# A change to a kernel

A Trainium2 kernel in Tile. Each change is traced through the code before it is run; then its result is given, and at the end why.

## The inputs

From the reference program:

~~~python
D_MODEL = 1024
BATCH = 1
SEQ = 2048
DEPTH = 2
N_MIXERS = 2
N_ATTN_LAYERS = (DEPTH + 1) // 2
N_POOL_LAYERS = DEPTH // 2
N_HEADS = 16
QK_NOPE_DIM = 64
QK_ROPE_DIM = 32
V_HEAD_DIM = 64
Q_LORA_RANK = 256
KV_LORA_RANK = 128
ROPE_THETA = 10000.0
Q_BLOCK = 128
POOL_WINDOWS = (2, 4, 8, 16)
N_POOL_GROUPS = 4
POOL_GROUP_DIM = D_MODEL // N_POOL_GROUPS
N_EXPERT_GROUPS = 8
EXPERTS_PER_GROUP = 8
N_EXPERTS = N_EXPERT_GROUPS * EXPERTS_PER_GROUP
TOP_K_IN_GROUP = 2
D_EXPERT = 256
EXPERT_BLOCK = 128
DEEPNORM_ALPHA = (2 * DEPTH) ** 0.25
DEEPNORM_BETA = (8 * DEPTH) ** -0.25
LN_EPS = 1e-5
RMS_EPS = 1e-6
kernel_name = 'mla_pool_hier_moe_deepnorm'
_drawn_inputs = setup_inputs
def setup_inputs(seed: int = 0) -> dict:
    key = jax.random.key(seed)
    ks = jax.random.split(key, 24)
    f32 = jnp.float32
    nrm = lambda k, shape, s: jax.random.normal(k, shape, f32) * s
    LAT = Q_LORA_RANK + KV_LORA_RANK + QK_ROPE_DIM
    return {
        'x': jax.random.normal(ks[0], (BATCH, SEQ, D_MODEL), f32),
        'positions': (jnp.arange(SEQ, dtype=jnp.int32)[None, :]
                      + jax.random.randint(ks[1], (BATCH, 1), 0, 4096, dtype=jnp.int32)),
        'ln_g': 1.0 + nrm(ks[2], (DEPTH, 2, D_MODEL), 0.02),
        'ln_b': nrm(ks[3], (DEPTH, 2, D_MODEL), 0.02),
        'mla_w_in': nrm(ks[4], (N_ATTN_LAYERS, D_MODEL, LAT), D_MODEL ** -0.5),
        'mla_q_norm': 1.0 + nrm(ks[5], (N_ATTN_LAYERS, Q_LORA_RANK), 0.02),
        'mla_w_uq': nrm(ks[6], (N_ATTN_LAYERS, Q_LORA_RANK, N_HEADS * (QK_NOPE_DIM + QK_ROPE_DIM)), Q_LORA_RANK ** -0.5),
        'mla_kv_norm': 1.0 + nrm(ks[7], (N_ATTN_LAYERS, KV_LORA_RANK), 0.02),
        'mla_w_ukv': nrm(ks[8], (N_ATTN_LAYERS, KV_LORA_RANK, N_HEADS * (QK_NOPE_DIM + V_HEAD_DIM)), KV_LORA_RANK ** -0.5),
        'mla_w_o': nrm(ks[9], (N_ATTN_LAYERS, N_HEADS * V_HEAD_DIM, D_MODEL), (N_HEADS * V_HEAD_DIM) ** -0.5 * DEEPNORM_BETA),
        'pool_w': nrm(ks[10], (N_POOL_LAYERS, N_POOL_GROUPS, POOL_GROUP_DIM, POOL_GROUP_DIM), POOL_GROUP_DIM ** -0.5 * DEEPNORM_BETA),
        'pool_b': nrm(ks[11], (N_POOL_LAYERS, D_MODEL), 0.02),
        'pool_scale': 1.0 + nrm(ks[12], (N_POOL_LAYERS, D_MODEL), 0.1),
        'moe_w_grp': nrm(ks[13], (DEPTH, D_MODEL, N_EXPERT_GROUPS), D_MODEL ** -0.5),
        'moe_b_grp': nrm(ks[14], (DEPTH, N_EXPERT_GROUPS), 0.01),
        'moe_w_exp': nrm(ks[15], (DEPTH, D_MODEL, N_EXPERTS), D_MODEL ** -0.5),
        'moe_b_exp': nrm(ks[16], (DEPTH, N_EXPERTS), 0.01),
        'moe_w1': nrm(ks[17], (DEPTH, N_EXPERTS, D_MODEL, D_EXPERT), D_MODEL ** -0.5),
        'moe_w3': nrm(ks[18], (DEPTH, N_EXPERTS, D_MODEL, D_EXPERT), D_MODEL ** -0.5),
        'moe_w2': nrm(ks[19], (DEPTH, N_EXPERTS, D_EXPERT, D_MODEL), D_EXPERT ** -0.5 * DEEPNORM_BETA),
    }
def setup_inputs(seed=0):
    import zlib
    import numpy as np
    out = dict(_drawn_inputs(seed))
    spreads = {}
    factors = {'mla_q_norm': 8.0,
     'mla_kv_norm': 8.0,
     'pool_b': 3.723,
     'moe_b_grp': 7.327,
     'moe_b_exp': 26.989}
    for name, (base, spread) in spreads.items():
        noise = np.random.default_rng([zlib.crc32(name.encode()), seed]).standard_normal(out[name].shape)
        drawn = base * np.exp(spread * noise) if base else spread * noise
        out[name] = __import__('jax').numpy.asarray(drawn.astype(out[name].dtype))
    for name, factor in factors.items():
        out[name] = (out[name] * factor).astype(out[name].dtype)
    return out
~~~

## The kernel

This version passes the check below. Parts that the changes do not touch are left out, as marked.

~~~python
import math
from contextlib import ExitStack
import numpy as np
import concourse.bass as bass
import concourse.tile as tile
from concourse import mybir
F32 = mybir.dt.float32
F32R = mybir.dt.float32r
BF16 = mybir.dt.bfloat16
I32 = mybir.dt.int32
U32 = mybir.dt.uint32
AF = mybir.ActivationFunctionType
ALU = mybir.AluOpType
AX = mybir.AxisListType
PSUM = bass.MemoryType.PSUM
DRAM = bass.MemoryType.DRAM
P = 128
S = 2048
D = 1024
NT = S // P
ND = D // P
NE = 64
# ... lines 23 to 28 stand in the diff
NBIG = 3
BIG_AT = 22
TABLE_AT = (20, 28, 36)
NBUF = 4
FAR = 8192
NWO = 5
LATE = -4
# ... lines 36 to 42 stand in the diff
NF = F // P
EMPTY = 1.0e6
H = 16
DN = 64
DR = 32
# ... lines 48 to 50 left out
LAT = QL + KL + DR
DQ = DN + DR
TB = 512
NB = S // TB
SCALE = DQ ** -0.5
RMS_EPS = 1e-6
LN_EPS = 1e-5
# ... lines 58 to 63 stand in the diff
    nc = tc.nc
    c = Consts()
    c.ident = pool.tile([P, P], F32, name="ident")
    nc.gpsimd.memset(c.ident, 1.0)
    nc.gpsimd.affine_select(c.ident, c.ident, pattern=[[-1, P]], compare_op=ALU.is_equal, fill=0.0,
                            base=0, channel_multiplier=1)
    c.ones = pool.tile([P, P], F32, name="ones")
    nc.gpsimd.memset(c.ones, 1.0)
    c.onesb = pool.tile([P, P], BF16, name="onesb")
    nc.gpsimd.memset(c.onesb, 1.0)
    c.trib = pool.tile([P, P], BF16, name="trib")
    nc.gpsimd.affine_select(c.trib, c.onesb, pattern=[[1, P]], compare_op=ALU.is_gt, fill=0.0,
                            base=0, channel_multiplier=-1)
# ... lines 77 to 88 stand in the diff
                            base=-HP, channel_multiplier=1)
    nc.gpsimd.affine_select(c.swap[:, HP:], c.ones[0:SL - HP, HP:], pattern=[[-1, HP]], compare_op=ALU.is_equal, fill=0.0,
                            base=0, channel_multiplier=1)
    c.iotai = pool.tile([P, P], I32, name="iotai")
    nc.gpsimd.iota(c.iotai, pattern=[[1, P]], base=0, channel_multiplier=0)
# ... lines 94 to 96 left out
    nc.gpsimd.iota(c.toki, pattern=[[P, NT]], base=1, channel_multiplier=1)
    c.tok1 = pool.tile([P, NT], F32, name="tok1")
    nc.vector.tensor_copy(c.tok1, c.toki)
    c.half = pool.tile([P, 2], F32, name="half")
    nc.vector.tensor_scalar(c.half[:, 0:1], c.tok1[:, 0:1], HP + 0.5, None, op0=ALU.is_lt)
    nc.vector.tensor_scalar(c.half[:, 1:2], c.tok1[:, 0:1], HP + 0.5, None, op0=ALU.is_gt)
    c.row = pool.tile([P, 1], F32, name="row")
    nc.vector.tensor_scalar(c.row, c.half[:, 1:2], float(-HP), -1.0, op0=ALU.mult, op1=ALU.add)
    nc.vector.tensor_tensor(c.row, c.row, c.tok1[:, 0:1], op=ALU.add)
    return c
def run_slots(starts):
    starts = {k: list(v) for k, v in starts.items()}
    active = []
    slot = min(starts)
# ... lines 111 to 121 left out
def split(nc, hi, lo, src, lo_engine=None):
    nc.scalar.copy(hi, src)
    (lo_engine or nc.vector).tensor_tensor(lo, src, hi.bitcast(F32), op=ALU.subtract)
# ... lines 125 to 139 left out
def rope_tables(tc, pool, w, positions, freq, cs):
# ... lines 141 to 146 left out
    def stages():
# ... lines 148 to 178 left out
        for j in range(P // DR):
            rows = slice(j * DR, (j + 1) * DR)
# ... lines 181 to 184 left out
def projections(tc, c, I, QN, QR, K, KR, V, CS, after):
    nc = tc.nc
    with ExitStack() as ctx, ExitStack() as ctxa:
        pa = ctxa.enter_context(tc.tile_pool(name="pj0", bufs=2, reuse_waits="tile"))
        psa = ctxa.enter_context(tc.tile_pool(name="pj_ps0", bufs=2, space=PSUM, reuse_waits="tile"))
        p1 = ctx.enter_context(tc.tile_pool(name="pj1", bufs=1, side="right", reuse_waits="tile"))
        p2 = ctx.enter_context(tc.tile_pool(name="pj2", bufs=2, side="right", reuse_waits="tile"))
        ps = ctx.enter_context(tc.tile_pool(name="pj_ps", bufs=2, side="right", space=PSUM, reuse_waits="tile"))
        xr = {}
        def load_x(t):
            xr[t] = pa.tile([P, ND, 256], F32, name="xr")
            for j in range(2 if t == 0 else 1):
                sl = slice(j * P, (j + 1) * P) if t == 0 else slice(0, 256)
# ... lines 198 to 201 left out
        def wsplit(wt, ap, lo_engine=None, width=1024):
            rows = max(1, width // wt[0].shape[2])
# ... lines 204 to 220 left out
        def latents(t):
# ... lines 222 to 224 left out
            yield from wait_stages(4)
# ... lines 226 to 228 left out
            for h in range(2):
                hs = slice(4 * h, 4 * h + 4)
# ... lines 231 to 248 left out
            ln = pa.tile([P, LAT], F32, name="ln")
# ... lines 250 to 272 left out
            pt = ps.tile([P, TB], F32, name="pt", bufs=4)
# ... lines 274 to 318 left out
                pv = ps.tile([P, TB], F32, name="pt", bufs=4)
# ... lines 320 to 347 left out
        base = 4 + 4 * 3 + 17
# ... lines 349 to 362 left out
class Router:
    def __init__(self, tc, c, pool, work, psum, psum1, w_grp, b_grp, w_exp, b_exp, tag):
        nc = tc.nc
        self.tc, self.nc, self.c = tc, nc, c
        self.work, self.psum = work, psum
        self.wr = pool.tile([P, ND, NG + NE], F32, name="wr")
        nc.sync.dma_start(self.wr[:, :, 0:NG], w_grp.rearrange("(k p) g -> p k g", p=P))
        nc.sync.dma_start(self.wr[:, :, NG:], w_exp.rearrange("(k p) g -> p k g", p=P))
        self.br = pool.tile([P, NG + NE], F32, name="br")
        nc.scalar.dma_start(self.br[:, 0:NG], b_grp.partition_broadcast(P))
        nc.scalar.dma_start(self.br[:, NG:], b_exp.partition_broadcast(P))
        self.ohsum = pool.tile([P, NE], BF16, name=f"ohsum{tag}")
        nc.gpsimd.memset(self.ohsum, 0.0)
        self.exp_ = pool.tile([P, NT, 2], F32, name=f"rexp{tag}")
        self.pos = pool.tile([P, NT, 2], F32, name=f"rpos{tag}")
        self.val = pool.tile([P, NT, 2, 2], F32, name=f"rval{tag}")
        for k in range(2):
            nc.gpsimd.tensor_scalar(self.val[:, :, k, 0], c.tok1, 1.0, float(k * S), op0=ALU.mult, op1=ALU.add)
        self.ptab = psum1.tile([P, P], F32, name="ptab")
        self.perm = pool.tile([P, 2, NE], F32, name=f"perm{tag}")
        self.order = pool.tile([1, NE], I32, name=f"order{tag}")
        self.big = pool.tile([P, NBIG], F32, name=f"big{tag}")
        self.arranged = False
    def tile(self, t, xT):
# ... lines 387 to 419 left out
        nc.vector.tensor_scalar(g8, gf, float(NJ), None, op0=ALU.mult)
# ... lines 421 to 426 left out
        ps = w.tile([P, 1], F32, name="ps", bufs=4)
        nc.scalar.activation(pe, em[:, 0:2], AF.Exp, bias=nem, accum_out=ps)
        den = w.tile([P, 1], F32, name="den", bufs=4)
        nc.vector.tensor_tensor(den, ps, gs, op=ALU.mult)
# ... lines 431 to 460 left out
    def arrange(self, twice):
# ... lines 462 to 469 left out
        above = w.tile([P, 2, NE], F32, name="ov", bufs=2)[:, 0]
        nc.vector.tensor_scalar(above, every, mine, None, op0=ALU.is_gt)
        rank = w.tile([P, 1], F32, name="erank", bufs=1)
        nc.vector.tensor_reduce(rank, above, axis=AX.X, op=ALU.add)
        late = w.tile([P, 1], F32, name="late", bufs=1)
        nc.vector.tensor_scalar(late, rank, NP - 0.5, None, op0=ALU.is_gt)
        col = w.tile([P, 1], F32, name="ecol", bufs=1)
        nc.vector.tensor_scalar(col, rank, -2.0, float(NE + NP - 1), op0=ALU.mult, op1=ALU.add)
        nc.vector.scalar_tensor_tensor(col, col, late, rank, op0=ALU.mult, op1=ALU.add)
        for v in range(2):
            nc.vector.tensor_scalar(self.perm[:, v, :], c.iota[:, 0:NE], col, c.half[:, v:v + 1], op0=ALU.is_equal, op1=ALU.mult)
# ... lines 481 to 484 left out
        nc.vector.tensor_copy(self.order, po[0:1, 0:NE])
        nc.vector.tensor_copy(self.big, po[:, 0:NBIG])
        self.arranged = True
    def finish(self, pool, tag):
        nc, c, w = self.nc, self.c, self.work
        val = w.tile([P, 2, NP], F32, name="fval", bufs=1)
        nc.gpsimd.memset(val, 0.0)
        flat = w.tile([P, P], F32, name="ohp", bufs=2)
        nc.vector.tensor_copy(flat, self.ptab)
        pt = self.psum.tile([P, 2, NE], F32, name="plog")
        nc.tensor.matmul(pt, flat, self.perm.rearrange("p v e -> p (v e)"), start=True, stop=True)
# ... lines 496 to 517 stand in the diff
        nc.vector.tensor_copy(v, val)
        val = v
    em = w.tile([P, n], F32, name="sre", bufs=1)
    nc.vector.tensor_scalar(em, val, 0.5, EMPTY, op0=ALU.is_lt, op1=ALU.mult)
    d = w.tile([P, n], F32, name="srd", bufs=1)
    nc.vector.scalar_tensor_tensor(d, val, -1.0, em, op0=ALU.add, op1=ALU.add)
    hi = w.tile([P, n], F32, name="srh", bufs=1)
    nc.vector.tensor_scalar(hi, d, S - 0.5, float(-S), op0=ALU.is_gt, op1=ALU.mult)
    isrc = pool.tile([P, n], I32, name=f"isrc{tag}")
    nc.vector.tensor_tensor(isrc, d, hi, op=ALU.add)
    idst = pool.tile([P, n], I32, name=f"idst{tag}")
    nc.vector.tensor_copy(idst, d)
    return isrc, idst
class Attention:
    def __init__(self, tc, c, QN, QR, K, KR, V, M, R, OT):
        self.tc, self.nc, self.c = tc, tc.nc, c
        self.QN, self.QR, self.K, self.KR, self.V, self.M, self.R, self.OT = QN, QR, K, KR, V, M, R, OT
        self.kt, self.vs, self.qs, self.live = {}, {}, {}, {}
        self.ready, self.loaded = set(), set()
        self.order = [(hp, b) for hp in range(H // 2) for b in range(NB)]
        self.ctx = ExitStack()
        self.maxima_of_all = self.all_maxima()
    def pool(self, name, bufs, **kw):
        return self.ctx.enter_context(self.tc.tile_pool(name=name, bufs=bufs, reuse_waits="tile", **kw))
    def begin(self):
# ... lines 543 to 548 left out
        nc.gpsimd.affine_select(self.maskb, self.maskb, pattern=[[-1, P]], compare_op=ALU.is_ge, fill=-1.0e30,
                                base=0, channel_multiplier=1)
        self.maskt = p0.tile([P, P], F32, name="maskt")
        nc.gpsimd.memset(self.maskt, 0.0)
        nc.gpsimd.affine_select(self.maskt, self.maskt, pattern=[[1, P]], compare_op=ALU.is_ge, fill=-1.0e30,
                                base=0, channel_multiplier=-1)
# ... lines 555 to 591 left out
    def maxima(self, hp, b):
# ... lines 593 to 615 left out
        pt = self.psm.tile([P, TB], F32, name="pm", bufs=2)
# ... lines 617 to 629 left out
    def finish(self, hp, b, po, acc):
# ... lines 631 to 662 left out
        queue = nc.scalar if (hp, b) == self.order[-1] else nc.sync
# ... lines 664 to 682 left out
    def apply(self, hp, b, k, pe, c0):
# ... lines 684 to 687 left out
        last = k == 4 * b + 3
# ... lines 689 to 696 left out
    def run(self, wo):
# ... lines 698 to 702 left out
        self.ps = self.pool("at_ps", 2, space=PSUM)
# ... lines 704 to 726 left out
        while pending:
            g = self.apply(*pending.pop(0))
            if g:
                active.append(g)
# ... lines 731 to 733 left out
        self.ctx.close()
def normalize(nc, w, z, total):
    nm = w.tile([P, 1], F32, name="lnnm", bufs=4)
    if total.shape[1] == 2:
        nc.vector.tensor_scalar(nm, total[:, 0:1], total[:, 1:2], -1.0 / D, op0=ALU.add, op1=ALU.mult)
    else:
        nc.vector.tensor_scalar(nm, total, -1.0 / D, None, op0=ALU.mult)
    yield
    sq = w.tile([P, D], BF16, name="lnsq", bufs=1)
# ... lines 743 to 745 left out
    nc.vector.tensor_scalar(rs, rs, 1.0 / D, LN_EPS, op0=ALU.mult, op1=ALU.add)
    rsqrt(nc, w, rs)
    nb = w.tile([P, 1], F32, name="lnnb", bufs=4)
    nc.vector.tensor_tensor(nb, nm, rs, op=ALU.mult)
# ... lines 750 to 761 stand in the diff
        nc = self.nc
        yield from normalize(nc, self.work, z, total)
        yield
        nc.gpsimd.tensor_tensor(z, z, self.g, op=ALU.mult)
        yield
        nc.vector.tensor_tensor(dst, z, self.b, op=ALU.add)
def transposed(nc, c, ps, work, x, out):
    xT = work.tile([P, ND, P], F32, name="rxT")
    out.append(xT)
    for half in range(2):
        pt = ps.tile([P, 4, P], F32, name="rpt", bufs=2)
        for j in range(4):
            k = half * 4 + j
            nc.tensor.transpose(pt[:, j, :], x[:, k * P:(k + 1) * P], c.ident)
        yield
        nc.scalar.copy(xT[:, half * 4:half * 4 + 4, :], pt)
class OutWeights:
    def __init__(self, tc, I, pool):
        self.nc, self.w_o = tc.nc, I["w_o"]
        self.parts = [self.pair(pool, k) for k in range(NWO)]
    @staticmethod
    def pair(pool, k):
        return [pool.tile([P, D], F32R, name=f"wo{s}{k}") for s in "HL"]
    def fill(self, k, raw):
        self.nc.sync.dma_start(raw, self.w_o[k * P:(k + 1) * P, :])
        split(self.nc, *self.parts[k], raw)
def output_projection(tc, c, I, wo, OT, X1, rt_pool, prefetch):
    nc = tc.nc
    with ExitStack() as ctx:
        p1 = ctx.enter_context(tc.tile_pool(name="op1", bufs=1, reuse_waits="tile"))
        ps = ctx.enter_context(tc.tile_pool(name="op_ps", bufs=2, space=PSUM, reuse_waits="tile"))
        ps1 = ctx.enter_context(tc.tile_pool(name="op_ps1", bufs=1, space=PSUM, reuse_waits="tile"))
        w = ctx.enter_context(tc.tile_pool(name="op2", bufs=2, reuse_waits="tile"))
        for k in range(NWO, ND):
            wo.parts.append(wo.pair(p1, k))
            wo.fill(k, w.tile([P, D], F32, name="z", bufs=4))
# ... lines 798 to 800 left out
        def token_tile(t):
            sl = slice(t * P, (t + 1) * P)
# ... lines 803 to 809 left out
            for half in range(2):
                pz = ps.tile([P, 512], F32, name="pz", bufs=3)
                hs = slice(half * 512, half * 512 + 512)
# ... lines 813 to 823 left out
            xT = []
            yield from transposed(nc, c, ps1, w, z, xT)
            yield
            yield from rt.tile(t, lambda k: xT[0][:, k, :])
# ... lines 828 to 832 left out
def residual(nc, w, X, Y, sl, out, loads, x=None):
    t0 = sl.start
    ya = w.tile([P, D], F32, name="rya", bufs=6)
    nc.sync.dma_start(ya, Y[sl, :])
    yb = w.tile([P, D], F32, name="ryb")
    loads.append(nc.sync.dma_start(yb, Y[t0 + S:t0 + S + P, :]))
    if x is None:
        x = w.tile([P, D], F32, name="rx")
        nc.sync.dma_start(x, X[sl, :])
    yield
    nc.gpsimd.tensor_tensor(ya, ya, yb, op=ALU.add)
    yield
    total = w.tile([P, 1], F32, name="rtotal", bufs=4)
    nc.vector.scalar_tensor_tensor(ya, x, ALPHA, ya, op0=ALU.mult, op1=ALU.add, accum_out=total)
    out += [ya, total]
class PoolMixer:
    def __init__(self, tc, c, I, pool):
        self.tc, self.c, self.I = tc, c, I
        self.band = [pool.tile([P, 4, P], F32, name=f"band{i}") for i in range(3)]
        self.pw = pool.tile([P, 4, 2, F], F32, name="pw")
        self.ag = pool.tile([P, D], F32, name="ag")
        self.gcol = pool.tile([P, ND], F32, name="gcol")
        self.cpair = pool.tile([P, D], F32R, name="cpair")
        self.csel = pool.tile([P, P], F32R, name="csel")
    def build(self, row, square):
        nc, c, I = self.tc.nc, self.c, self.I
        pw, ag, gcol, cpair = self.pw, self.ag, self.gcol, self.cpair
# ... lines 860 to 866 stand in the diff
            nc.gpsimd.affine_select(same, c.ones, pattern=[[1, P]], compare_op=ALU.is_ge, fill=0.0,
                                    base=0, channel_multiplier=-1)
            nc.gpsimd.affine_select(same, same, pattern=[[-1, P]], compare_op=ALU.is_gt, fill=0.0,
                                    base=win, channel_multiplier=1)
            cnt = square()
            nc.vector.tensor_scalar(cnt, c.iota, 1.0, float(win), op0=ALU.add, op1=ALU.min)
            nc.vector.reciprocal(cnt, cnt)
            nc.vector.tensor_tensor(first, same, cnt, op=ALU.mult)
            nc.vector.tensor_tensor(first, first, c.ident, op=ALU.subtract)
            nc.vector.scalar_tensor_tensor(same, same, 1.0 / win, c.ident, op0=ALU.mult, op1=ALU.subtract)
            nc.gpsimd.memset(before, 1.0 / win)
            nc.gpsimd.affine_select(before, before, pattern=[[-1, P]], compare_op=ALU.is_gt, fill=0.0,
                                    base=win - P, channel_multiplier=1)
        yield
        psc = row()
        nc.scalar.dma_start(psc, I["pool_scale"].partition_broadcast(P))
# ... lines 883 to 888 stand in the diff
                                               pw[:, g, k, :], op0=ALU.mult, op1=ALU.mult)
        yield
        nc.vector.tensor_tensor(const, const, psc, op=ALU.mult)
        lb = row()
        nc.scalar.dma_start(lb, I["ln_b"][0, 1].partition_broadcast(P))
        nc.vector.scalar_tensor_tensor(const, lb, ALPHA, const, op0=ALU.mult, op1=ALU.add)
        nc.scalar.copy(cpair, const)
        nc.vector.tensor_tensor(cpair[HP:], const[HP:], cpair[HP:].bitcast(F32), op=ALU.subtract)
        one = square()
        nc.vector.tensor_tensor(one[:, 0:1], c.ident[:, 0:1], c.ident[:, HP:HP + 1], op=ALU.add)
        nc.vector.tensor_copy(self.csel, one[:, 0:1].broadcast_to([P, P]))
def pool_layer(tc, c, I, mixer, X1, Y, X3, rt_pool, prefetch):
    nc = tc.nc
    with ExitStack() as ctx:
        p1 = ctx.enter_context(tc.tile_pool(name="pl1", bufs=1, reuse_waits="tile"))
        ps = ctx.enter_context(tc.tile_pool(name="pl_ps", bufs=2, space=PSUM, reuse_waits="tile"))
        ps1 = ctx.enter_context(tc.tile_pool(name="pl_ps1", bufs=1, space=PSUM, reuse_waits="tile"))
        w = ctx.enter_context(tc.tile_pool(name="pl2", bufs=2, reuse_waits="tile"))
        band, pw, ag, cpair, csel = mixer.band, mixer.pw, mixer.ag, mixer.cpair, mixer.csel
        x2s, loads = {}, []
        n2 = rt = None
        def token_tile(t):
            sl = slice(t * P, (t + 1) * P)
# ... lines 912 to 920 left out
            for half in range(2):
                pt = ps1.tile([P, 4, P], F32, name="rpt", bufs=2)
# ... lines 923 to 933 left out
            for half in range(2):
                hs = slice(half * 512, half * 512 + 512)
# ... lines 936 to 948 left out
            xT = []
            yield from transposed(nc, c, ps1, w, x3, xT)
            yield
            yield from rt.tile(t, lambda k: xT[0][:, k, :])
# ... lines 953 to 964 left out
class Moe:
    def __init__(self, tc, c, X, Y, w1, w3, w2, wpool, tag):
        self.tc, self.nc, self.c = tc, tc.nc, c
        self.X, self.Y = X, Y
        self.w1, self.w3, self.w2 = w1, w3, w2
        self.wpool, self.tag = wpool, tag
        self.w, self.scat, self.last = {}, [], {}
        pairs = list(range(NBIG, NBIG + BIG_AT)) + list(range(NBIG)) + list(range(NBIG + BIG_AT, NP))
        self.jobs = [(kind, p) for p in pairs for kind in ("xab" if p < NBIG else "ab")]
        self.experts = [p + NP * side for p in pairs for side in range(2)]
    def load(self, number, pool=None):
        nc = self.nc
        e = nc.values_load(number, engines=[mybir.EngineType.SP], min_val=0, max_val=NE - 1,
                           skip_runtime_bounds_check_because="a number of an expert, or 0 past the list's end")
        pool = pool or self.wpool
        w13 = pool.tile([P, ND, 2, F], F32, name="w13")
        nc.sync.dma_start(w13[:, :, 0, :], self.w1[e].rearrange("(k p) f -> p k f", p=P))
        nc.sync.dma_start(w13[:, :, 1, :], self.w3[e].rearrange("(k p) f -> p k f", p=P))
# ... lines 983 to 988 stand in the diff
            bounds_check=S - 1, oob_is_err=False)
        return xg
    def scatter(self, y, idx):
        st = self.nc.gpsimd.indirect_dma_start(
            out=self.Y, out_offset=bass.IndirectOffsetOnAxis(ap=idx, axis=0), in_=y, in_offset=None,
            bounds_check=2 * S - 1, oob_is_err=False)
        for s in self.scat:
            self.tc.declare_no_dep(st.ins, s.ins, reason="every row of the result is written once")
        self.scat.append(st)
    def load_next(self, until, extra):
        i = len(self.w)
        j = self.experts[i]
        self.w[j] = self.load(self.r.order[0:1, j:j + 1], extra if i % NBUF >= 3 and i < until else None)
    def gather_job(self, g):
        kind, p = self.wide[g]
# ... lines 1004 to 1010 stand in the diff
        nc = self.nc
        for half in range(2):
            pt = self.psum.tile([P, 4, P], F32, name="pt", bufs=2)
            for j in range(4):
                k = half * 4 + j
                nc.tensor.transpose(pt[:, j], xg[:, k * P:(k + 1) * P], self.c.ident)
            hi, lo = (t[:, half * 4:half * 4 + 4, 0:P] for t in xT)
            split(nc, hi, lo, pt)
# ... lines 1019 to 1051 stand in the diff
    def down(self, hT, w2, y1=None, yb=None):
        nc = self.nc
        y = self.pool.tile([P, D], F32, name="y", bufs=2) if y1 is None else y1
        for half in range(2):
            hs = slice(half * 512, half * 512 + 512)
            wH, wL = (self.pool.tile([P, NF, 512], F32R, name=f"w2{s}", bufs=2) for s in "HL")
            split(nc, wH, wL, w2[:, :, hs], nc.gpsimd)
            py = self.psum.tile([P, 512], F32, name="py", bufs=2)
            for k in range(NF):
                for a, b in ((0, wH), (1, wH), (0, wL)):
                    nc.tensor.matmul(py, hT[a][:, k, :], b[:, k], start=(k == 0 and b is wH and a == 0),
                                     stop=(k == NF - 1 and b is wL))
            if y1 is None:
# ... lines 1065 to 1071 stand in the diff
            yield
        self.r = rt()
        for i in range(3):
            with self.tc.issue_after(last().ins):
                self.load_next(0, None)
            yield
    def main(self, rt, pool, psum, extra, until, aside):
        self.r, self.pool, self.psum = rt, pool, psum
        nc, r = self.nc, rt
        self.xg = [pool.tile([P, D], F32, name=f"xg{i}", bufs=1) for i in range(3)]
        self.xb = pool.tile([3 * HB, D], F32, name="xb", bufs=1)
        yb = pool.tile([2 * HB, D], F32, name="yb", bufs=1)
        for t in self.xg + [self.xb]:
            nc.gpsimd.memset(t, 0.0)
        self.wide = [j for j in self.jobs if j[0] != "b"]
        self.extra = []
        xT, hT, y1 = {}, {}, None
        def turn(g):
            xT[self.wide[g]] = self.new_xT()
            self.turn(self.xg[g % 3], xT[self.wide[g]])
# ... lines 1092 to 1094 left out
        self.turn_b(self.wide[0][1], xT[self.wide[0]])
        at = -1
        for i, job in enumerate(self.jobs + [None]):
            kind, p = job or (None, None)
            if job and kind != "b":
                g = self.wide.index(job)
            if job:
                e = self.experts.index(p + NP * (kind == "b"))
                while len(self.w) < min(NE, e + (NBUF + 1 if e + NBUF < until else 4)):
                    self.load_next(until, extra)
                if e == until + 1 and at < e:
                    aside = aside()
                at = e
# ... lines 1108 to 1114 stand in the diff
                if after[0] == "a":
                    self.turn_b(after[1], xT[after])
            elif until >= NE:
                aside = aside()
            if i == 0:
                self.counts()
            if i > 0:
                kind0, q = self.jobs[i - 1]
                w2 = self.w[q + NP * (kind0 == "b")][1]
                if kind0 == "x":
                    self.scatter(self.down(hT.pop(i - 1), w2), self.extra[q][2])
# ... lines 1126 to 1137 stand in the diff
                if at > until or not job:
                    next(aside, None)
                if i in TABLE_AT:
                    j = len(self.extra)
                    self.extra.append(self.table(r.big[:, j:j + 1], float(P), j))
    def counts(self):
        nc, c, r, pool = self.nc, self.c, self.r, self.pool
        def col(name, n=1):
            return pool.tile([NE, n], F32, name=name, bufs=1)
        pc = self.psum.tile([P, 2, F], F32, name="ph", bufs=2)
        nc.tensor.matmul(pc[:NE, 0, 0:1], r.ohsum, c.onesb[:, 0:1], start=True, stop=True)
        own = col("cown", 2)
        nc.vector.tensor_copy(own[:, 0:1], pc[:NE, 0, 0:1])
        nc.vector.tensor_copy(own[:, 1:2], c.tok1[:NE, 0:1])
        perm = r.perm[:NE, 0, :]
        other = col("other", NE)
        nc.gpsimd.memset(other[:, 0:NP], 0.0)
        nc.vector.tensor_copy(other[:, NP:], perm[:, 0:NP])
        pc = self.psum.tile([P, 2, F], F32, name="ph", bufs=2)
        nc.tensor.matmul(pc[:NE, 0, 0:2], perm, own, start=True, stop=True)
        nc.tensor.matmul(pc[:NE, 0, 2:3], other, own[:, 0:1], start=True, stop=True)
        cnt = col("cnt", 3)
        nc.vector.tensor_copy(cnt, pc[:NE, 0, 0:3])
        lim, first = col("lim"), col("cfirst")
# ... lines 1162 to 1168 stand in the diff
        nc.vector.tensor_scalar(thr, c.iota[:NE, 0:S // P], float(P), lim, op0=ALU.mult, op1=ALU.add)
        cmp = col("cmp", S // P)
        nc.vector.tensor_scalar(cmp, thr, cnt[:, 0:1], None, op0=ALU.is_lt)
        ov = col("ov1")
        nc.vector.tensor_reduce(ov, cmp, axis=AX.X, op=ALU.add)
        pcum = self.psum.tile([P, 2, F], F32, name="ph", bufs=2)
        nc.tensor.matmul(pcum[:NE, 0, 0:1], c.triinc[:NE, :NE], ov, start=True, stop=True)
        cum = col("cum", 2)
        nc.vector.tensor_copy(cum[:, 1:2], pcum[:NE, 0, 0:1])
        nc.vector.tensor_tensor(cum[:, 0:1], cum[:, 1:2], ov, op=ALU.subtract)
        member, after = col("member", NE), col("after", NE)
        nc.vector.tensor_scalar(member, c.iota[:NE, 0:NE], cum[:, 0:1], None, op0=ALU.is_ge)
        nc.vector.tensor_scalar(after, c.iota[:NE, 0:NE], cum[:, 1:2], None, op0=ALU.is_ge)
        nc.vector.tensor_tensor(member, member, after, op=ALU.subtract)
        first = col("first")
        nc.vector.tensor_scalar(first, cum[:, 0:1], float(-P), lim, op0=ALU.mult, op1=ALU.add)
        vals = col("vals", 2 * NE)
        nc.vector.tensor_scalar(vals[:, 0:NE], member, cnt[:, 1:2], None, op0=ALU.mult)
        nc.vector.tensor_scalar(after, member, float(FAR), float(-FAR), op0=ALU.mult, op1=ALU.add)
        nc.vector.tensor_scalar(vals[:, NE:], member, first, None, op0=ALU.mult)
        pb = self.psum.tile([P, 2, F], F32, name="ph", bufs=2)
# ... lines 1190 to 1204 left out
    def table(self, expert, first, tag):
        nc, c, r, pool = self.nc, self.c, self.r, self.pool
        sel = pool.tile([P, NT * 2], F32, name="sel", bufs=1)
        nc.vector.tensor_scalar(sel, r.exp_.rearrange("p t k -> p (t k)"), expert, None, op0=ALU.is_equal)
        vs = pool.tile([P, NT * 2, 2], F32, name="vs", bufs=1)
        nc.vector.tensor_tensor(vs, r.val.rearrange("p t k v -> p (t k) v"),
# ... lines 1211 to 1213 left out
        pt = self.psum.tile([P, NF, P], F32, name="pt2", bufs=1)
        for i in range(NT * 2):
            oh = pool.tile([P, P], F32, name="ohv", bufs=2)
            nc.vector.tensor_scalar(oh, c.iota, pr[:, i:i + 1], None, op0=ALU.is_equal)
            nc.tensor.matmul(pt[:, 0, 0:2], oh, vs[:, i, :], start=(i == 0), stop=(i == NT * 2 - 1))
        g = pool.tile([P, 1], F32, name=f"govf{tag}", bufs=1)
        nc.vector.tensor_copy(g, pt[:, 0, 1:2])
# ... lines 1221 to 1227 stand in the diff
            joh = pool.tile([P, NE], F32, name="joh", bufs=1)
            nc.vector.tensor_scalar(joh, c.iota[:, 0:NE], self.jt, None, op0=ALU.is_equal)
            jm = pool.tile([P, 2, NE], F32, name="jm", bufs=1)
            nc.vector.tensor_tensor(jm, self.bl, joh.unsqueeze(1).broadcast_to([P, 2, NE]), op=ALU.mult)
            eb = pool.tile([P, 2], F32, name="eb", bufs=1)
            nc.vector.tensor_reduce(eb, jm, axis=AX.X, op=ALU.add)
            nc.vector.tensor_scalar(self.jt, self.jt, 1.0, None, op0=ALU.add)
            ei = pool.tile([1, 1], I32, name="eit", bufs=1)
            nc.vector.tensor_copy(ei, eb[0:1, 0:1])
            w13, w2 = self.load(ei)
# ... lines 1238 to 1244 stand in the diff
        dp = ctx.enter_context(tc.tile_pool(name="dram", bufs=1, space=DRAM))
        cp = ctx.enter_context(tc.tile_pool(name="consts", bufs=1, reuse_waits="tile"))
        X1 = dp.tile([S, D], F32, name="X1")
        X3 = dp.tile([S, D], F32, name="X3")
        Y = [dp.tile([2 * S, D], F32, name=f"Y{i}") for i in range(2)]
        QN = dp.tile([H, DN, S], F32, name="QN")
        QR = dp.tile([H, DR, S], F32, name="QR")
        K = dp.tile([H, DN, S], F32, name="K")
        KR = dp.tile([DR, S], F32, name="KR")
        CS = dp.tile([4, DR // 2, S], F32, name="CS")
        V = dp.tile([S, H * DV], F32, name="V")
        M = dp.tile([H // 2, NB, 8, P], F32, name="M")
        R = dp.tile([H // 2, NB, 2, 2 * TB], F32, name="R")
        OT = dp.tile([2, H * DV, S], F32, name="OT")
        c = make_consts(tc, cp)
        rp = ctx.enter_context(tc.tile_pool(name="rt", bufs=1, reuse_waits="tile"))
        attn = Attention(tc, c, QN, QR, K, KR, V, M, R, OT)
        projections(tc, c, I, QN, QR, K, KR, V, CS, attn.begin)
        wos = ctx.enter_context(ExitStack())
        wo = OutWeights(tc, I, wos.enter_context(tc.tile_pool(name="wo", bufs=1, side="right", reuse_waits="tile")))
        attn.run(wo)
        wp = ctx.enter_context(tc.tile_pool(name="wp", bufs=3, reuse_waits="tile"))
        moe = [Moe(tc, c, X, Y[i], I["w1"][i], I["w3"][i], I["w2"][i], wp, str(i)) for i, X in enumerate((X1, X3))]
        def experts(i, rt, until, aside):
            with tc.tile_pool(name="mp", bufs=2, reuse_waits="tile") as mp, tc.tile_pool(name="mps", bufs=2, space=PSUM, reuse_waits="tile") as mps, ExitStack() as ex:
                extra = ex.enter_context(tc.tile_pool(name="wx", bufs=1, side="right", reuse_waits="tile"))
                def stages():
                    ex.close()
                    return aside(lambda: mp.tile([P, D], F32, name="y", bufs=2), lambda: mp.tile([P, P], F32, name="ohv", bufs=2))
                moe[i].main(rt, mp, mps, extra, until, stages)
                moe[i].overflow()
        rt = output_projection(tc, c, I, wo, OT, X1, rp, moe[0].prefetch)
        wos.close()
        with ExitStack() as mix:
            mixers = []
            def mixing(row, square):
                pool = mix.enter_context(tc.tile_pool(name="mix", bufs=1, side="right", reuse_waits="tile"))
                mixers.append(PoolMixer(tc, c, I, pool))
# ... lines 1283 to 1296 stand in the diff
            norm = norms[0]
            norm.work = w
            def token_tile(t):
                sl = slice(t * P, (t + 1) * P)
                z = []
                yield from residual(nc, w, X3, Y[1], sl, z, [], xs[t] if t < NX else None)
                o = w.tile([P, D], F32, name="fo")
                yield from norm(o, *z)
                nc.scalar.dma_start(out[sl, :], o)
            run_slots({t: [token_tile(t)] for t in range(NT)})
def kernel(**inputs):
    import concourse.bacc as bacc
    from concourse.bass_utils import run_bass_kernel_spmd
# ... lines 1310 to 1315 left out
    arrays = {
        "xT": a["x"][0].T,
# ... lines 1318 to 1341 left out
    I = {k[3:-5]: nc.dram_tensor(k, v.shape, mybir.dt.from_np(v.dtype), kind="ExternalInput").ap()
# ... lines 1343 to 1348 left out
~~~

## The check

Each version is built for the chip and then run in the instruction-level simulator with its race detector on. The run must end, and the outputs must be finite and agree with the reference within bounds. A version can fail by a data race, a semaphore race, a deadlock, NaN or inf, wrong values, a read of memory that it has not written, or a refusal by the build. The simulator fills memory that was never written with NaN and refuses most reads of bytes that still belong to an earlier tile. Tile gives a tile its slot at its first write; tiles of one tag take their slots in the order in which the code first writes them, while other ready work may be reordered; a deadlock over slots is found when the kernel is built. The race detector takes semaphore waits and drains, with what follows from them, as order. Queue order serves between TensorE's matmuls and transposes, except in the row-tile case below; on another engine it does not order a compute instruction's write after an earlier compute instruction's read, whatever the distance. It also counts as data races, when nothing orders them, two engines on one PSUM bank and 32-partition quadrant, reads included; two matmuls from different row tiles of one tiling mode into one bank and quadrant; and two Pool instructions in which different Q7 cores both read or both write the same 16 partitions, the cores being counted from each operand's start partition. A wait on an engine's compute instruction covers its earlier compute instructions. Most reads of SBUF or PSUM bytes last written under another tensor's name are refused, padding included.

## Change 1, to the kernel above

~~~diff
--- before.py
+++ after.py
@@ -23,6 +23,8 @@
 NP = NE // 2
 HP = P // 2
 HB = 32
+HN = 16
+WIDE = 16
 SL = P + HB
 ORDER_AT = 9
 FETCH_AT = 30
@@ -36,7 +38,7 @@
 ROPE_AT = 0
 MIX_AT = 44
 LAST_AT = 64
-NX = 4
+NX = 12
 NG = 8
 NJ = 8
 F = 256
@@ -58,6 +60,8 @@
 ALPHA = 4 ** 0.25
 TWO_PI = 2 * math.pi
 PI_LO = 3.1415925
+def own_slots(p):
+    return HB if p < WIDE else HN
 class Consts:
     pass
 def make_consts(tc, pool):
@@ -77,12 +81,10 @@
     c.triinc = pool.tile([P, P], F32, name="triinc")
     nc.gpsimd.affine_select(c.triinc, c.ones, pattern=[[1, P]], compare_op=ALU.is_ge, fill=0.0,
                             base=0, channel_multiplier=-1)
-    c.fold = pool.tile([P, P], F32, name="fold")
-    nc.gpsimd.memset(c.fold[:, HB:HP], 0.0)
-    nc.gpsimd.affine_select(c.fold[:, 0:HB], c.ones[:, 0:HB], pattern=[[-1, HB]], compare_op=ALU.is_equal, fill=0.0,
-                            base=0, channel_multiplier=1)
-    nc.gpsimd.affine_select(c.fold[:, HP:], c.ones[:, HP:], pattern=[[1, HP]], compare_op=ALU.is_equal, fill=0.0,
-                            base=HP + 1 - SL, channel_multiplier=1)
+    flips = pool.tile([P, HP + HB - HN], F32, name="flips")
+    nc.gpsimd.affine_select(flips, c.ones[:, 0:flips.shape[1]], pattern=[[1, flips.shape[1]]], compare_op=ALU.is_equal, fill=0.0,
+                            base=1 - HP - HB, channel_multiplier=1)
+    c.flip = {n: flips[:, HB - n:HB - n + HP] for n in (HB, HN)}
     c.swap = pool.tile([SL - HP, P], F32, name="swap")
     nc.gpsimd.memset(c.swap[:, HB:HP], 0.0)
     nc.gpsimd.affine_select(c.swap[:, 0:HB], c.ones[0:SL - HP, 0:HB], pattern=[[-1, HB]], compare_op=ALU.is_equal, fill=0.0,
@@ -496,22 +498,26 @@
         tab = w.tile([P, 2, NE], F32, name="rk", bufs=2)
         nc.vector.tensor_copy(tab, pt)
         pf = self.psum.tile([P, 2, NP], F32, name="plog")
-        nc.tensor.matmul(pf, c.fold, tab[:, :, NP:], start=True, stop=True)
+        sh, own = slice(HP, P), slice(0, HP)
+        wide, narrow = (HB, slice(0, WIDE)), (HN, slice(WIDE, NP))
+        for n, ps in (wide, narrow):
+            for v in range(2):
+                nc.tensor.matmul(pf[sh, v, ps], c.flip[n], tab[:, v, NP + ps.start:NP + ps.stop], start=True, stop=True)
         fb = w.tile([P, 2, NP], F32, name="ffb", bufs=1)
-        nc.vector.tensor_copy(fb, pf)
-        sh, own, few = slice(HP, P), slice(0, HP), slice(0, HB)
+        nc.vector.tensor_copy(fb[sh], pf[sh])
         free = w.tile([P, NP], F32, name="ffree", bufs=1)
         nc.vector.tensor_scalar(free[sh], tab[sh, 0, 0:NP], 0.5, None, op0=ALU.is_lt)
         for v in range(2):
             nc.vector.tensor_tensor(fb[sh, v, :], fb[sh, v, :], free[sh], op=ALU.mult)
         nc.vector.tensor_copy(val[own, 0, :], tab[own, 0, 0:NP])
         nc.vector.tensor_tensor(val[sh, 0, :], tab[sh, 0, 0:NP], fb[sh, 0, :], op=ALU.add)
-        nc.vector.tensor_copy(val[few, 1, :], fb[few, 0, :])
+        for n, ps in (wide, narrow):
+            nc.vector.tensor_copy(val[0:n, 1, ps], tab[0:n, 0, NP + ps.start:NP + ps.stop])
         self.isrc, self.idst = slot_rows(nc, w, pool, val.rearrange("p a b -> p (a b)"), NE, tag)
         self.gate = pool.tile([P, NE], F32, name=f"gate{tag}")
         nc.vector.tensor_copy(self.gate[:, 0:NP], tab[:, 1, 0:NP])
         nc.vector.tensor_copy(self.gate[own, NP:], fb[sh, 1, :])
-        nc.vector.tensor_copy(self.gate[HP:HP + HB, NP:], fb[few, 1, :])
+        nc.vector.tensor_copy(self.gate[HP:HP + HB, NP:], tab[0:HB, 1, NP:])
 def slot_rows(nc, w, pool, val, n, tag):
     if val.space != bass.MemoryType.SB:
         v = w.tile([P, n], F32, name="srv", bufs=1)
@@ -750,12 +756,11 @@
     yield
     nc.scalar.activation(z, z, AF.Identity, bias=nb, scale=rs)
 class Norm:
-    def __init__(self, tc, pool, work, g, b, tag, queue=None):
+    def __init__(self, tc, pool, work, g, b, tag, queue=None, tiles=None):
         nc = tc.nc
         self.nc, self.work = nc, work
         queue = queue or nc.scalar
-        self.g = pool.tile([P, D], F32, name=f"lng{tag}")
-        self.b = pool.tile([P, D], F32, name=f"lnb{tag}")
+        self.g, self.b = tiles or (pool.tile([P, D], F32, name=f"ln{x}{tag}") for x in "gb")
         queue.dma_start(self.g, g.partition_broadcast(P))
         queue.dma_start(self.b, b.partition_broadcast(P))
     def __call__(self, dst, z, total):
@@ -860,7 +865,6 @@
         nc.scalar.dma_start(pw, I["pool_w"].rearrange("g (k p) d -> p g k d", p=P))
         nc.scalar.dma_start(gcol, I["ln_g"][0, 1].rearrange("(k p) -> p k", p=P))
         nc.scalar.dma_start(ag, I["ln_g"][0, 1].partition_broadcast(P))
-        nc.vector.tensor_scalar(ag, ag, ALPHA, None, op0=ALU.mult)
         for g, win in enumerate((2, 4, 8, 16)):
             yield
             first, same, before = (b[:, g, :] for b in self.band)
@@ -883,6 +887,7 @@
         const = row()
         nc.scalar.dma_start(const, I["pool_b"].partition_broadcast(P))
         yield
+        nc.vector.tensor_scalar(ag, ag, ALPHA, None, op0=ALU.mult)
         for g in range(4):
             for k in range(2):
                 nc.vector.scalar_tensor_tensor(pw[:, g, k, :], psc[:, g * F:(g + 1) * F], gcol[:, 2 * g + k:2 * g + k + 1],
@@ -983,6 +988,10 @@
         w2 = pool.tile([P, NF, D], F32, name="w2")
         self.loaded = nc.sync.dma_start(w2, self.w2[e].rearrange("(k p) d -> p k d", p=P))
         return w13, w2
+    def spare(self, name):
+        t = self.wpool.tile([P, ND, 2, F] if name == "w13" else [P, NF, D], F32, name=name)
+        t = t.rearrange("p a b c -> p (a b c)" if name == "w13" else "p a b -> p (a b)")
+        return [t[:, i:i + D] for i in range(0, t.shape[1], D)]
     def gather(self, xg, idx):
         self.last["Pool"] = self.nc.gpsimd.indirect_dma_start(
             out=xg, out_offset=None, in_=self.X, in_offset=bass.IndirectOffsetOnAxis(ap=idx, axis=0),
@@ -1004,7 +1013,8 @@
         self.gather(self.xg[g % 3], self.extra[p][1] if kind == "x" else self.r.isrc[:, p:p + 1])
         if kind == "a":
             b = p % 3 * HB
-            self.gather(self.xb[b:b + HB], self.r.isrc[0:HB, NP + p:NP + p + 1])
+            n = own_slots(p)
+            self.gather(self.xb[b:b + n], self.r.isrc[0:n, NP + p:NP + p + 1])
     def new_xT(self):
         return [self.pool.tile([P, ND, SL], F32R, name=f"xT{s}", bufs=2) for s in "HL"]
     def turn(self, xg, xT):
@@ -1019,33 +1029,31 @@
     def turn_b(self, p, xT):
         nc = self.nc
         pt = self.psum.tile([P, ND, HB], F32, name="ptb", bufs=1)
-        b = p % 3 * HB
+        b, n = p % 3 * HB, own_slots(p)
         for k in range(ND):
-            nc.tensor.transpose(pt[:, k, :], self.xb[b:b + HB, k * P:(k + 1) * P], self.c.ident[b:b + HB, b:b + HB])
-        split(nc, xT[0][:, :, P:], xT[1][:, :, P:], pt)
-    def up(self, xT, which, w13, gate):
+            nc.tensor.transpose(pt[:, k, :n], self.xb[b:b + n, k * P:(k + 1) * P], self.c.ident[b:b + n, b:b + n])
+        split(nc, xT[0][:, :, P:P + n], xT[1][:, :, P:P + n], pt[:, :, :n])
+    def up(self, xT, rows, w13, gate):
         nc = self.nc
-        n = SL - HP if which else P
-        sl = slice(SL - n if which else 0, SL if which else P)
+        n = rows.stop - rows.start
         ph = self.psum.tile([P, 2, F], F32, name="ph", bufs=2)
         for k0 in range(0, ND, 2):
             wH, wL = (self.pool.tile([P, 2, 2, F], F32R, name=f"w{s}", bufs=3) for s in "HL")
             split(nc, wH, wL, w13[:, k0:k0 + 2])
             for k in range(2):
                 for a, b in ((0, wH), (1, wH), (0, wL)):
-                    nc.tensor.matmul(ph[:n], xT[a][:, k0 + k, sl], b[:, k], start=(k0 + k == 0 and b is wH and a == 0),
+                    nc.tensor.matmul(ph[:n], xT[a][:, k0 + k, rows], b[:, k], start=(k0 + k == 0 and b is wH and a == 0),
                                      stop=(k0 + k == ND - 1 and b is wL))
         sg = self.pool.tile([P, F], F32, name="sg", bufs=1)
         self.last["Act"] = nc.scalar.activation(sg[:n], ph[:n, 0, :], AF.Silu)
         h = self.pool.tile([P, F], F32, name="h", bufs=2)
         self.last["DVE"] = nc.vector.scalar_tensor_tensor(h[:n], sg[:n], gate[:n], ph[:n, 1, :], op0=ALU.mult, op1=ALU.mult)
         return h
-    def turn_h(self, h, which=0):
+    def turn_h(self, h, n=P, order=None):
         nc = self.nc
-        n = SL - HP if which else P
         pt = self.psum.tile([P, NF, P], F32, name="pt2", bufs=1)
         for k in range(NF):
-            nc.tensor.matmul(pt[:, k, :], h[:n, k * P:(k + 1) * P], self.c.swap if which else self.c.ident, start=True, stop=True)
+            nc.tensor.matmul(pt[:, k, :], h[:n, k * P:(k + 1) * P], (self.c.ident if order is None else order)[:n], start=True, stop=True)
         hT = [self.pool.tile([P, NF, P], F32R, name=f"hT{s}", bufs=2) for s in "HL"]
         split(nc, *hT, pt)
         return hT
@@ -1065,7 +1073,7 @@
                 (nc.scalar.copy if half == 0 else nc.vector.tensor_copy)(y[:, hs], py)
             else:
                 nc.vector.tensor_tensor(y1[HP:, hs], y1[HP:, hs], py[HP:, :], op=ALU.add)
-                nc.scalar.copy(yb[:, hs], py[0:HB, :])
+                nc.scalar.copy(yb[:, hs], py[0:yb.shape[0], :])
         return y
     def prefetch(self, rt, last):
         while rt() is None or not rt().arranged:
@@ -1108,7 +1116,8 @@
                 if kind != "b" and g + 2 < len(self.wide):
                     self.gather_job(g + 2)
                 gate = self.extra[p][0] if kind == "x" else r.gate[:, p + NP * (kind == "b")].unsqueeze(1)
-                h = self.up(xT["a" if kind == "b" else kind, p], kind == "b", self.w[p + NP * (kind == "b")][0], gate)
+                rows = slice(HP, P + own_slots(p)) if kind == "b" else slice(0, P)
+                h = self.up(xT["a" if kind == "b" else kind, p], rows, self.w[p + NP * (kind == "b")][0], gate)
                 if kind != "b" and g + 1 < len(self.wide):
                     turn(g + 1)
                 after = self.jobs[i + 1] if i + 1 < len(self.jobs) else (None, None)
@@ -1126,12 +1135,12 @@
                 elif kind0 == "a":
                     y1 = self.down(hT.pop(i - 1), w2)
                 else:
-                    b = q % 2 * HB
-                    self.down(hT.pop(i - 1), w2, y1, yb[b:b + HB])
+                    b, n = q % 2 * HB, own_slots(q)
+                    self.down(hT.pop(i - 1), w2, y1, yb[b:b + n])
                     self.scatter(y1, r.idst[:, q:q + 1])
-                    self.scatter(yb[b:b + HB], r.idst[0:HB, NP + q:NP + q + 1])
+                    self.scatter(yb[b:b + n], r.idst[0:n, NP + q:NP + q + 1])
             if job:
-                hT[i] = self.turn_h(h, kind == "b")
+                hT[i] = self.turn_h(h, HP + own_slots(p), self.c.swap) if kind == "b" else self.turn_h(h)
             with ExitStack() as behind:
                 for x in self.last.values():
                     behind.enter_context(self.tc.issue_after(x.ins))
@@ -1162,7 +1171,9 @@
         nc.vector.tensor_scalar(lim, cnt[:, 2:3], float(HP), float(P), op0=ALU.max, op1=ALU.min)
         nc.vector.tensor_scalar(first, c.tok1[:NE, 0:1], NP + 0.5, float(HB), op0=ALU.is_lt, op1=ALU.mult)
         nc.vector.scalar_tensor_tensor(lim, lim, -1.0, first, op0=ALU.mult, op1=ALU.add)
-        more = col("more")
+        fewer, more = col("fewer"), col("more")
+        nc.vector.tensor_scalar(fewer, c.tok1[:NE, 0:1], NP + WIDE + 0.5, float(HN - HB), op0=ALU.is_gt, op1=ALU.mult)
+        nc.vector.tensor_tensor(lim, lim, fewer, op=ALU.add)
         nc.vector.tensor_scalar(more, c.tok1[:NE, 0:1], NBIG + 0.5, float(P), op0=ALU.is_lt, op1=ALU.mult)
         nc.vector.scalar_tensor_tensor(lim, lim, float(SL), more, op0=ALU.add, op1=ALU.add)
         thr = col("thr", S // P)
@@ -1221,7 +1232,7 @@
         return (g, *slot_rows(nc, pool, pool, pt[:, 0, 0:1], 1, f"ovf{tag}"))
     def overflow(self):
         nc, tc, c, pool = self.nc, self.tc, self.c, self.pool
-        why = "4096 choices leave fewer than 64 blocks without a slot, which begin at 97 tokens of a pair"
+        why = "4096 choices leave fewer than 64 blocks without a slot, which begin at 81 tokens of a pair"
         n = nc.values_load(self.total, min_val=0, max_val=NE, skip_runtime_bounds_check_because=why)
         with tc.For_i(0, n):
             self.scat = []
@@ -1238,7 +1249,7 @@
             g, isrc, idst = self.table(eb[:, 0:1], eb[:, 1:2], "")
             xT = self.new_xT()
             self.turn(self.gather(self.xg[0], isrc), xT)
-            self.scatter(self.down(self.turn_h(self.up(xT, 0, w13, g)), w2), idst)
+            self.scatter(self.down(self.turn_h(self.up(xT, slice(0, P), w13, g)), w2), idst)
 def program(tc, I, out):
     nc = tc.nc
     with ExitStack() as ctx:
@@ -1283,14 +1294,16 @@
                 return mixers[0].build(row, square)
             experts(0, rt, MIX_AT, mixing)
             rt = pool_layer(tc, c, I, mixers[0], X1, Y[0], X3, rp, moe[1].prefetch)
-        last, norms, xs = ctx.enter_context(ExitStack()), [], []
+        norms, xs = [], []
         def ending(row, square):
-            pool = last.enter_context(tc.tile_pool(name="fin0", bufs=1, side="right", reuse_waits="tile"))
             with tc.issue_after(moe[1].loaded.ins):
-                norms.append(Norm(tc, pool, None, I["ln_g"][1, 1], I["ln_b"][1, 1], "11", nc.sync))
-                for t in range(NX):
-                    xs.append(pool.tile([P, D], F32, name=f"fx{t}"))
-                    nc.sync.dma_start(xs[t], X3[t * P:(t + 1) * P, :])
+                gb = moe[1].spare("w2")
+                norms.append(Norm(tc, None, None, I["ln_g"][1, 1], I["ln_b"][1, 1], "11", nc.sync, gb))
+                while len(xs) < NX:
+                    for x in moe[1].spare("w13"):
+                        t = len(xs)
+                        nc.sync.dma_start(x, X3[t * P:(t + 1) * P, :])
+                        xs.append(x)
             yield
         experts(1, rt, LAST_AT, ending)
         with tc.tile_pool(name="fin2", bufs=6, reuse_waits="tile") as w:
~~~

### Trace

Step 1. Hunks in order.
- Constants: `HN = 16`, `WIDE = 16`, `NX` 4 to 12, `own_slots(p)`.
- `make_consts`: `c.fold` goes; `flips` [128, 80] comes, with two [128, 64] views in `c.flip`.
- `Router.finish`: one matmul becomes four into `pf` (tag `plog`), and `fb`, `val`, `gate` are filled differently.
- `Norm`: optional `tiles`.
- `PoolMixer.build`: the ALPHA scaling of `ag` moves after two yields.
- `Moe.spare`: takes tiles of tags `w13` and `w2` from `wpool`.
- `gather_job`, `turn_b`, `up`, `turn_h`, `down`, scatters: 32 own rows become 32 or 16.
- `counts`: a `fewer` term in `lim`. `overflow`: text and a slice argument.
- `program`: pool `fin0` goes; the final norm's tables and 12 x tiles sit in `spare` tiles.

Step 2. `flips`: the fill keeps ones where p + j = 95. `c.flip[n]` column m is j = 32 - n + m, so p = 63 + n - m. For n = 32, m = 0 picks row 95 and m = 63 picks row 32, as the old fold did (base 64 + 1 - 160 = -95). For n = 16 the rows are 79 down to 16. The views span columns 0..63 and 16..79, inside 80.

Step 3. Do the four matmuls into `pf[sh, v, ps]`, each with `start=True`, damage one another? They share a bank and quadrants 2 and 3. The Trainium skill's PSUM page says that such a matmul clears bits, not data. Columns are disjoint (v by 0..15 or 16..31) and nothing accumulates, so all four results stand. M is 64, starting at partition 64. Queue order serves on TensorE, and K is 128 in all four.

Step 4. Unwritten reads in `finish`: `fb[sh]` is copied for rows 64..127 over all columns, and later reads of `fb` are `fb[sh, ...]` only. `val` was memset, and `val[0:n, 1, ps]` covers the own slots; rows 16..31 of narrow columns stay 0, hence EMPTY. `gate[own, NP:]` takes `fb[sh, 1, :]`, and rows 64..95 take `tab[0:HB, 1, NP:]`. Both are one-input copies. Every row that `up` reads, 0..95 or 0..79, is written.

Step 5. Narrow rows, p = 16: `rows` = 64..143, n = 80. `turn_b` writes xT columns 128..143, so 64..143 are all written. `ph[:80]` is written and read over the same rows. In `turn_h`, h[:80] meets `c.swap[:80]`: columns 0..15 come from rows 64..79, columns 16..63 are zero, and columns 64..127 come from rows 0..63. `py[0:16]` goes to `yb[b:b+16]`, scattered by `idst[0:16]`. For p = 0, n is 32 and the old shapes return. `xb` starts at 0, 32 or 64, matched by `ident[b:b+n, b:b+n]`. Widths agree throughout.

Step 6. `counts` against `finish`: column 32 + p has limit 160 - max(64, other), capped at other = 128. `fewer` is -16 where index + 1 > 48.5, so from column 48, which is pair p = 16. That gives 144 - other. In `finish`, with `other` big rows used, free rows 64 + m hold slots 79 - m, so slots 16 up to 143 - other. The two agree, and the rest goes to overflow.

Step 7. `ag`: the DMA precedes the scaling in code, and the scaling still precedes `pool_layer`'s use of the finished mixer. The intervening `for g` bands do not touch `ag`. Closed on the printed lines of `build`.

Step 8. `spare`. The pool is `wp`, `bufs=3`. A `w13` tile is 8·2·256 = 4096 floats, four rows of D; `w2` is 2048, two rows. `ending` takes one `w2` (g and b) and runs `while len(xs) < NX`: 0 to 4, 4 to 8, 8 to 12, so three `w13` tiles, each written by `nc.sync.dma_start(x, ...)`. That is all three slots of tag `w13`. The three waits for the last experts' reads are ordinary slot waits, and those reads come earlier in the code.

Step 9. When does `ending` run? `LAST_AT = 64` and `NE = 64`, so `elif until >= NE: aside = aside()` applies on the trip with `job` None, and `if at > until or not job: next(aside, None)` runs the body to its `yield`. This is inside `main`. The next line in `experts` is `moe[i].overflow()`.

Step 10. Does anything after that need a `w13` slot before the x tiles die? In `overflow`, inside `with tc.For_i(0, n)`, stands `w13, w2 = self.load(ei)`. No pool is passed, so `pool = pool or self.wpool`, and `w13 = pool.tile([P, ND, 2, F], F32, name="w13")` asks for a fourth tile of the tag. Could `wx` supply it? `stages` calls `ex.close()`, and the call names no such pool. Could the overflow's tile go first? Tiles of one tag are first written in code order, and the spare tiles come before.

Step 11. When are the spare `w13` tiles released? Their readers are in the final `token_tile`: `xs[t] if t < NX` goes to `residual`, where `scalar_tensor_tensor(ya, x, ALPHA, ya, ...)` reads x. The oldest spare tile holds t = 0..3. Its read needs `ya`, loaded from `Y[1]`. Overflow's `self.scatter(...)` writes `self.Y`, which is `Y[1]`, so that load follows the loop. The loop's scatter follows `down`, which follows `up` on the new `w13`. The circle is: overflow's `w13` write, release of a spare tile, read of x, load of `Y[1]`, overflow's scatter, overflow's `w13` write.

Step 12. Would n = 0 at run time break it? The slot is assigned and its wait placed at build, where n is only a loaded value; the loop body is traced all the same. The former version kept x in `fin0`, outside `wp`, so overflow's three `w13` slots returned once the last experts were done.

Step 13. For tag `w2`: one slot of three is held by g and b, so two remain and overflow's single `w2` can take one. That one does not block. `Norm` unpacks a list of exactly two slices, so that is sound too.

Step 14. Weighing: routing, shapes and PSUM use close. The `w13` circle does not depend on schedule or data, and slot allocation meets it at build, before anything runs. The forecast is a deadlock over the slots of `wp`, found while the kernel is built.

Verdict before the run: it deadlocks (chance of passing: 8 in 100).

### Result

The version deadlocked.

~~~text
DeadlockException: Deadlock detected!
Tile w13_31959 (needed by I-31935, BassTileLoopBlock from kernel.py::1237) is waiting for a slot of tag 'w13' (without tag= or offset=, a tile's tag is its name) of pool 'wp' (bufs=3); all of that tag's slots are held by w13_31913, w13_31918, w13_31923.
If the tiles on a line above must be live at the same time, raise bufs= for their tag or give some of them another tag.
  line 1358, in kernel: with tile.TileContext(nc) as tc:
~~~

## Trying a fix

Steps 8 to 11 found this fault: w13_31913, w13_31918 and w13_31923 are the three spare tiles that `NX = 12` fills, and w13_31959 is the `w13` load in overflow's loop block. Two spare tiles must be the limit, so `NX` becomes 8.

~~~diff
--- before.py
+++ after.py
@@ -39,5 +39,5 @@
 MIX_AT = 44
 LAST_AT = 64
-NX = 12
+NX = 8
 NG = 8
 NJ = 8
~~~

Two `w13` spares hold eight x tiles, and the third slot returns after the last experts' reads, so overflow's load no longer waits for the final norm. One `w2` spare leaves two slots. The `while` loop stops at exactly 8, and tiles 8 to 15 use `rx`, as tiles 4 to 15 did before. No space is added. The remaining risk is a fault in the narrow slots or in `finish` that the build stop hid. Chance of passing: 87 in 100.

The patched version passed the check.

The pass confirms that two spare `w13` tiles leave overflow a slot; the patched version was not run on a chip. The patch cures the fault and keeps `spare`, but gives up four of the 12 x tiles loaded early. One more spare `w2` tile could hold two of them and still leave overflow one slot, by count. The other hunks passed together, so none is proven alone.

## Why change 1 failed

The deciding rule is that all tiles of one tag in a pool share that tag's `bufs` slots, loop bodies included, and that a slot returns only after its tile's last use, here a read. The build's message states the shared slots; the path through `Y[1]` is read from the code. Before the change, x stood in pool `fin0`, outside `wp`, so no slot that overflow's loads need was held until the final norm.

On a chip. The build stops while the instructions are being ordered, so no program exists and nothing reaches a chip.

The trace in hindsight. The forecast was right, for the right cause. Steps 8 to 11 decided it, and they hold. Step 13's count, one `w2` slot held and two left, agrees with the message naming `w13` alone. The refusal came from the build, as step 12 said. The patched version keeps the changes to `flips`, `finish`, `own_slots`, `counts` and `ag`, so its pass in the simulator agrees with steps 2 to 7, though it tests no hunk alone. Step 7 rested partly on left-out lines of `pool_layer`. One count in step 1 is short: the scaling of `ag` moves past three `yield` statements, not two, and the one inside `for g, win` runs four times; nothing rests on it.

To carry over. When a change parks long-lived data in slots of a rotating pool tag, count the slots left for every later tile of that tag, loop bodies included, and check whether the parked tiles' readers depend on that later work.
